# Expert loop of the MoE: earlier slot selection and row lookup, item-private copies of row index and gate, and one semaphore for trash store and scatters

A Trainium2 kernel in raw Bass, reviewed for correctness before it was run.

## The reference

~~~python
import jax, jax.numpy as jnp
from jax import lax
import numpy as np
D_MODEL = 1024
BATCH = 1
SEQ = 512
DEPTH = 1
DEC_BATCH = 8
DEC_SEQ = 1
PAST_LEN = 4096
PAGE_SIZE = 128
RET_HEADS = 4
RET_QK_DIM = D_MODEL // 16
RET_V_DIM = D_MODEL // 8
RET_WIDTH = RET_HEADS * RET_V_DIM
CHUNK = 128
ROPE_BASE = 10000.0
POOL_WINDOWS = (2, 4, 8, 16)
POOL_GROUPS = len(POOL_WINDOWS)
POOL_WIDTH = D_MODEL - RET_WIDTH
POOL_GROUP_DIM = POOL_WIDTH // POOL_GROUPS
POOL_BUF = max(POOL_WINDOWS) - 1
Q_W = RET_HEADS * RET_QK_DIM
K_W = RET_HEADS * RET_QK_DIM
V_W = RET_WIDTH
G_W = RET_WIDTH
IN_WIDTH = Q_W + K_W + V_W + G_W + POOL_WIDTH
SPLITS = [Q_W, Q_W + K_W, Q_W + K_W + V_W, Q_W + K_W + V_W + G_W]
MIX_WIDTH = RET_WIDTH + POOL_WIDTH
N_EXPERTS = 64
TOP_K = 8
N_EXPERT_GROUPS = 8
TOP_GROUPS = 4
EXPERT_DIM = D_MODEL // 4
SHARED_DIM = EXPERT_DIM
ROUTE_SCALE = 2.5
MOE_BLOCK = 1024
EPS = 1e-6
kernel_name = 'hybrid_retention_pool_moe_step'
def rmsnorm(x, g):
    xf = x.astype(jnp.float32)
    y = xf * lax.rsqrt(jnp.mean(xf * xf, axis=-1, keepdims=True) + EPS)
    return (y * g.astype(jnp.float32)).astype(x.dtype)
def rotary(x, pos):
    half = x.shape[-1] // 2
    freqs = ROPE_BASE ** (-jnp.arange(half, dtype=jnp.float32) / half)
    ang = pos[:, None] * freqs[None, :]
    cos = jnp.cos(ang)[None, :, None, :]
    sin = jnp.sin(ang)[None, :, None, :]
    x1, x2 = x[..., :half], x[..., half:]
    return jnp.concatenate([x1 * cos - x2 * sin, x1 * sin + x2 * cos], axis=-1)
def ret_log_decay():
    return jnp.log(1.0 - 2.0 ** (-5.0 - jnp.arange(RET_HEADS, dtype=jnp.float32)))
def retention_chunk(s0, q, k, v):
    c = q.shape[1]
    lg = ret_log_decay()
    idx = jnp.arange(c, dtype=jnp.float32)
    diff = idx[:, None] - idx[None, :]
    causal = diff >= 0
    dmat = jnp.where(causal[None], jnp.exp(lg[:, None, None] * jnp.where(causal, diff, 0.0)[None]), 0.0)
    scores = jnp.einsum('bihd,bjhd->bhij', q, k) * dmat[None]
    inner = jnp.einsum('bhij,bjhe->bihe', scores, v)
    cross_decay = jnp.exp(lg[None, :] * (idx[:, None] + 1.0))
    cross = jnp.einsum('bihd,bhde->bihe', q, s0) * cross_decay[None, :, :, None]
    tail_decay = jnp.exp(lg[None, :] * (c - 1.0 - idx)[:, None])
    s_new = jnp.exp(lg * c)[None, :, None, None] * s0 + jnp.einsum('bjhd,bjhe,jh->bhde', k, v, tail_decay)
    return inner + cross, s_new
def retention(q, k, v, s0, chunk):
    b, l, h, _ = q.shape
    nc = l // chunk
    def to_chunks(t):
        return jnp.moveaxis(t.reshape(b, nc, chunk, h, t.shape[-1]), 1, 0)
    def step(s, qkv):
        o, s_new = retention_chunk(s, *qkv)
        return s_new, o
    s_fin, o = lax.scan(step, s0, (to_chunks(q), to_chunks(k), to_chunks(v)))
    o = jnp.moveaxis(o, 0, 1).reshape(b, l, h, v.shape[-1])
    return o, s_fin
def pool_mix(u, buf, start, w_pool, pool_scale):
    b, l, _ = u.shape
    ext = jnp.concatenate([buf.astype(u.dtype), u], axis=1)
    extf = ext.astype(jnp.float32)
    cs = jnp.concatenate([jnp.zeros((b, 1, POOL_WIDTH), jnp.float32), jnp.cumsum(extf, axis=1)], axis=1)
    pos = start + jnp.arange(l, dtype=jnp.float32)
    hi = cs[:, POOL_BUF + 1:]
    groups = []
    for gi, w in enumerate(POOL_WINDOWS):
        sl = slice(gi * POOL_GROUP_DIM, (gi + 1) * POOL_GROUP_DIM)
        lo = cs[:, POOL_BUF + 1 - w:POOL_BUF + 1 - w + l, sl]
        cnt = jnp.minimum(pos + 1.0, float(w))
        groups.append((hi[..., sl] - lo) / cnt[None, :, None] - extf[:, POOL_BUF:, sl])
    p = jnp.stack(groups, axis=2)
    p = jnp.einsum('blgc,gcd->blgd', p, w_pool.astype(jnp.float32)).reshape(b, l, POOL_WIDTH)
    p = p * pool_scale.astype(jnp.float32)
    return p.astype(u.dtype), ext[:, -POOL_BUF:]
def mixer(h, s_ret, s_pool, start, chunk, w_in, w_out, w_pool, pool_scale):
    b, l, _ = h.shape
    proj = jnp.einsum('bld,de->ble', h, w_in)
    q, k, v, g, u = jnp.split(proj, SPLITS, axis=-1)
    pos = start + jnp.arange(l, dtype=jnp.float32)
    q = rotary(q.reshape(b, l, RET_HEADS, RET_QK_DIM).astype(jnp.float32), pos)
    k = rotary(k.reshape(b, l, RET_HEADS, RET_QK_DIM).astype(jnp.float32), pos) * (RET_QK_DIM ** -0.5)
    v = v.reshape(b, l, RET_HEADS, RET_V_DIM).astype(jnp.float32)
    o, s_new = retention(q, k, v, s_ret.astype(jnp.float32), chunk)
    mu = jnp.mean(o, axis=-1, keepdims=True)
    var = jnp.mean(jnp.square(o - mu), axis=-1, keepdims=True)
    o = ((o - mu) * lax.rsqrt(var + EPS)).reshape(b, l, RET_WIDTH)
    o = (jax.nn.silu(g.astype(jnp.float32)) * o).astype(h.dtype)
    p, buf_new = pool_mix(u, s_pool, start, w_pool, pool_scale)
    y = jnp.einsum('ble,ed->bld', jnp.concatenate([o, p], axis=-1), w_out)
    return y, s_new.astype(s_ret.dtype), buf_new.astype(s_pool.dtype)
def moe_block(t, w_router, router_bias, w_eg, w_eu, w_ed, w_sg, w_su, w_sd):
    n = t.shape[0]
    scores = jax.nn.sigmoid(jnp.dot(t.astype(jnp.float32), w_router.astype(jnp.float32)))
    biased = scores + router_bias.astype(jnp.float32)
    grp = biased.reshape(n, N_EXPERT_GROUPS, N_EXPERTS // N_EXPERT_GROUPS)
    grp_score = lax.top_k(grp, 2)[0].sum(-1)
    _, gidx = lax.top_k(grp_score, TOP_GROUPS)
    gmask = jax.nn.one_hot(gidx, N_EXPERT_GROUPS, dtype=jnp.float32).sum(1) > 0
    emask = jnp.repeat(gmask, N_EXPERTS // N_EXPERT_GROUPS, axis=-1)
    _, eidx = lax.top_k(jnp.where(emask, biased, -jnp.inf), TOP_K)
    sel = jnp.take_along_axis(scores, eidx, axis=-1)
    wts = sel / jnp.sum(sel, axis=-1, keepdims=True) * ROUTE_SCALE
    gates = jnp.einsum('tk,tke->te', wts, jax.nn.one_hot(eidx, N_EXPERTS, dtype=jnp.float32))
    hg = jnp.einsum('td,edf->tef', t, w_eg)
    hu = jnp.einsum('td,edf->tef', t, w_eu)
    a = jax.nn.silu(hg) * hu * gates.astype(t.dtype)[:, :, None]
    routed = jnp.einsum('tef,efd->td', a, w_ed)
    shared = jnp.dot(jax.nn.silu(jnp.dot(t, w_sg)) * jnp.dot(t, w_su), w_sd)
    return routed + shared
def moe(h, w_router, router_bias, w_eg, w_eu, w_ed, w_sg, w_su, w_sd):
    b, l, d = h.shape
    n = b * l
    blk = min(MOE_BLOCK, n)
    nb = -(-n // blk)
    flat = jnp.pad(h.reshape(n, d), ((0, nb * blk - n), (0, 0)))
    out = lax.map(lambda t: moe_block(t, w_router, router_bias, w_eg, w_eu, w_ed, w_sg, w_su, w_sd),
                  flat.reshape(nb, blk, d))
    return out.reshape(nb * blk, d)[:n].reshape(b, l, d)
def trunk(x, c, s_ret, s_pool, start, chunk, norm1, norm2, norm_f, w_ada, b_ada, w_in, w_out, w_pool,
          pool_scale, w_router, router_bias, w_eg, w_eu, w_ed, w_sg, w_su, w_sd):
    cs = jax.nn.silu(c)
    new_ret, new_pool = [], []
    for li in range(DEPTH):
        mod = jnp.dot(cs, w_ada[li]) + b_ada[li]
        sh1, sc1, g1, sh2, sc2, g2 = jnp.split(mod, 6, axis=-1)
        h = rmsnorm(x, norm1[li]) * (1.0 + sc1[:, None]) + sh1[:, None]
        y, r_new, p_new = mixer(h, s_ret[li], s_pool[li], start, chunk, w_in[li], w_out[li], w_pool[li], pool_scale[li])
        x = x + g1[:, None] * y
        h = rmsnorm(x, norm2[li]) * (1.0 + sc2[:, None]) + sh2[:, None]
        x = x + g2[:, None] * moe(h, w_router[li], router_bias[li], w_eg[li], w_eu[li], w_ed[li],
                                  w_sg[li], w_su[li], w_sd[li])
        new_ret.append(r_new)
        new_pool.append(p_new)
    return rmsnorm(x, norm_f), jnp.stack(new_ret), jnp.stack(new_pool)
def setup_inputs(seed: int = 0) -> dict:
    key = jax.random.key(seed)
    ks = jax.random.split(key, 28)
    f32 = jnp.float32
    def nrm(k, shape, scale):
        return jax.random.normal(k, shape, f32) * scale
    return {
        'x_prompt': nrm(ks[0], (BATCH, SEQ, D_MODEL), 1.0),
        'x_sample': nrm(ks[1], (DEC_BATCH, DEC_SEQ, D_MODEL), 1.0),
        'c_prompt': nrm(ks[2], (BATCH, D_MODEL), 1.0),
        'c_sample': nrm(ks[3], (DEC_BATCH, D_MODEL), 1.0),
        'state_ret': nrm(ks[4], (DEPTH, DEC_BATCH, RET_HEADS, RET_QK_DIM, RET_V_DIM), 1.0),
        'state_pool': nrm(ks[5], (DEPTH, DEC_BATCH, POOL_BUF, POOL_WIDTH), 1.0),
        'norm1': 1.0 + nrm(ks[6], (DEPTH, D_MODEL), 0.02),
        'norm2': 1.0 + nrm(ks[7], (DEPTH, D_MODEL), 0.02),
        'norm_f': 1.0 + nrm(ks[8], (D_MODEL,), 0.02),
        'w_ada': nrm(ks[9], (DEPTH, D_MODEL, 6 * D_MODEL), 0.02),
        'b_ada': nrm(ks[10], (DEPTH, 6 * D_MODEL), 0.02),
        'w_in': nrm(ks[11], (DEPTH, D_MODEL, IN_WIDTH), D_MODEL ** -0.5),
        'w_out': nrm(ks[12], (DEPTH, MIX_WIDTH, D_MODEL), MIX_WIDTH ** -0.5),
        'w_pool': nrm(ks[13], (DEPTH, POOL_GROUPS, POOL_GROUP_DIM, POOL_GROUP_DIM), POOL_GROUP_DIM ** -0.5),
        'pool_scale': 1.0 + nrm(ks[14], (DEPTH, POOL_WIDTH), 0.1),
        'w_router': nrm(ks[15], (DEPTH, D_MODEL, N_EXPERTS), D_MODEL ** -0.5),
        'router_bias': nrm(ks[16], (DEPTH, N_EXPERTS), 0.01),
        'w_exp_gate': nrm(ks[17], (DEPTH, N_EXPERTS, D_MODEL, EXPERT_DIM), D_MODEL ** -0.5),
        'w_exp_up': nrm(ks[18], (DEPTH, N_EXPERTS, D_MODEL, EXPERT_DIM), D_MODEL ** -0.5),
        'w_exp_down': nrm(ks[19], (DEPTH, N_EXPERTS, EXPERT_DIM, D_MODEL), EXPERT_DIM ** -0.5),
        'w_sh_gate': nrm(ks[20], (DEPTH, D_MODEL, SHARED_DIM), D_MODEL ** -0.5),
        'w_sh_up': nrm(ks[21], (DEPTH, D_MODEL, SHARED_DIM), D_MODEL ** -0.5),
        'w_sh_down': nrm(ks[22], (DEPTH, SHARED_DIM, D_MODEL), SHARED_DIM ** -0.5),
    }
def reference(x_prompt, x_sample, c_prompt, c_sample, state_ret, state_pool, norm1, norm2, norm_f,
              w_ada, b_ada, w_in, w_out, w_pool, pool_scale, w_router, router_bias, w_exp_gate,
              w_exp_up, w_exp_down, w_sh_gate, w_sh_up, w_sh_down):
    b = x_prompt.shape[0]
    zero_ret = jnp.zeros((DEPTH, b, RET_HEADS, RET_QK_DIM, RET_V_DIM), state_ret.dtype)
    zero_pool = jnp.zeros((DEPTH, b, POOL_BUF, POOL_WIDTH), state_pool.dtype)
    y_prompt, ret_p, pool_p = trunk(x_prompt, c_prompt, zero_ret, zero_pool, 0, min(CHUNK, x_prompt.shape[1]),
                                    norm1, norm2, norm_f, w_ada, b_ada, w_in, w_out, w_pool, pool_scale,
                                    w_router, router_bias, w_exp_gate, w_exp_up, w_exp_down,
                                    w_sh_gate, w_sh_up, w_sh_down)
    y_sample, ret_s, pool_s = trunk(x_sample, c_sample, state_ret, state_pool, PAST_LEN, x_sample.shape[1],
                                    norm1, norm2, norm_f, w_ada, b_ada, w_in, w_out, w_pool, pool_scale,
                                    w_router, router_bias, w_exp_gate, w_exp_up, w_exp_down,
                                    w_sh_gate, w_sh_up, w_sh_down)
    return (y_prompt, y_sample, ret_p, pool_p, ret_s, pool_s)
_drawn_inputs = setup_inputs
def setup_inputs(seed=0):
    import zlib
    import numpy as np
    out = dict(_drawn_inputs(seed))
    spreads = {}
    factors = {}
    for name, (base, spread) in spreads.items():
        noise = np.random.default_rng([zlib.crc32(name.encode()), seed]).standard_normal(out[name].shape)
        drawn = base * np.exp(spread * noise) if base else spread * noise
        out[name] = __import__('jax').numpy.asarray(drawn.astype(out[name].dtype))
    for name, factor in factors.items():
        out[name] = (out[name] * factor).astype(out[name].dtype)
    return out
~~~

## The kernel before

This version passed the check below.

Parts that the change does not touch are left out, as marked.

~~~python
from contextlib import ExitStack
import numpy as np
import concourse.bass as bass
from concourse import mybir
F32 = mybir.dt.float32
I32 = mybir.dt.int32
ALU = mybir.AluOpType
ACT = mybir.ActivationFunctionType
AX_X = mybir.AxisListType.X
ds = bass.ds
P = 128
D = 1024
KD = D // P
SEQ = 512
NS = 8
NTOK = SEQ + NS
NT = 5
ROWS = [P, P, P, P, NS]
HALF = NTOK // 2
H = 4
QK = 64
VD = 128
POOL_W = (2, 4, 8, 16)
BUF = 15
PAD = 16
NE = 64
EF = 256
EPS = 1e-6
NCH = 12
TRASH = NTOK
ARENA = 53200
MAX_OVER = 32
NITEM = NE + MAX_OVER + 8
NO_SLOT = 640
NEG = -1.0e30
C_SIZES = dict(ident=P, rope=NT * 2 * 2 * QK, dmat=H * P, qdec=2 * P, kdec=H, gam=4, icnt=4 * 16,
               tri=P, ones=P, iota=NO_SLOT + P, tok=NT * 2, trash=2, before=64, rowok=NT,
               eye8=64, psel=P, ecol=1, bvals=8, islot=40, bm=4, bmul=4)
C_AT, _at = {}, 0
# ... lines 40 to 42 left out
C_W = _at
def constants():
# ... lines 45 to 83 left out
    put("iota", np.tile(np.arange(NO_SLOT + P), (P, 1)))
# ... lines 85 to 87 left out
    put("tok", tok)
    put("trash", np.stack([-(TRASH + p), TRASH + p], 1))
    put("before", np.tile((np.arange(8)[None, :] < np.arange(8)[:, None]).reshape(1, 64), (P, 1)))
    put("rowok", (np.arange(NT)[None] * P + p[:, None]) < NTOK)
    put("eye8", np.tile(np.eye(8).reshape(1, 64), (P, 1)))
    put("psel", np.outer(p == NS, np.ones(P)))
    put("ecol", p[:, None])
    put("islot", np.tile(np.arange(40), (P, 1)))
    put("bm", np.tile(np.arange(4), (P, 1)))
    put("bmul", np.tile(128.0 * (np.arange(4) + 1), (P, 1)))
    return c
class Chain:
    def __init__(self, eng, sem, start=0):
        self.eng, self.sem, self.start, self.n = eng, sem, start, 0
    def do(self, ins):
        ins.then_inc(self.sem, 1)
        self.n += 1
    def settle(self):
        self.eng.wait_ge(self.sem, self.start + self.n)
    def link(self, ins):
        self.do(ins)
        self.settle()
def build(nc, I, O):
    ctx = ExitStack()
    with ctx:
        def sem(name):
            return ctx.enter_context(nc.semaphore(name))
        arena = ctx.enter_context(nc.sbuf_tensor("arena", [P, ARENA], F32))
        top = [0]
        names = [0]
        def view(at, shape, dt=F32, rows=P):
            n = int(np.prod(shape))
            v = arena[0:rows, at:at + n]
            if dt != F32:
# ... lines 122 to 134 left out
        CST = place(C_W)
# ... lines 136 to 144 left out
        M = place(4 * NTOK + 4 * (PAD + NTOK) + 4 * NTOK + 8 * NTOK)
        W = place(18432)
        SM = place(64)
# ... lines 148 to 162 left out
        catT = view(M + 8 * NTOK + 4 * (PAD + NTOK), (8, NTOK))
        xg = view(M, (2, D))
        xgT = [view(M + 2048 + i * 1024, (KD, P)) for i in range(2)]
        sel = [view(M + 4096 + i * 640, (NT, P)) for i in range(2)]
# ... lines 167 to 170 left out
        Y = view(M + 7424, (2, D))
# ... lines 172 to 202 left out
        def tiny(shape, dt=F32, rows=P):
            at = small[0]
            small[0] += int(np.prod(shape))
            assert small[0] <= SM + 64
            return view(at, shape, dt, rows)
# ... lines 208 to 236 left out
        gsum = view(small_route + 2744, (8,))
        over = view(small_route + 2752, (4, 40), rows=NE)
        ov_w = view(small_route + 2912, (2, 40), rows=NE)
        cnt = view(small_route + 2992, (4,), rows=NE)
        present = view(small_route + 3000, (4,), rows=NE)
        place_o = view(small_route + 3008, (4,), rows=NE)
        rt_at = CST + C_AT["rope"]
        posm = view(rt_at, (NT, NE))
        gates = view(rt_at + 320, (NT, NE))
        table = view(rt_at + 640, (2, NITEM), I32, rows=1)
        tablef = view(bcA_at, (2, NITEM), rows=1)
        npair = view(rt_at + 640 + 2 * NITEM, (4,), I32, rows=1)
        info = [view(rt_at + 856 + 15 * i, (NT, 3)) for i in range(2)]
        gidx = view(rt_at + 890, (2,), I32)
        sidx = view(rt_at + 892, (2,), I32)
        got = view(rt_at + 894, (2, 3))
        tmpi = view(rt_at + 900, (1,))
        bank = [ctx.enter_context(nc.psum_tensor(f"bank{i}", [P, 512], F32)) for i in range(8)]
        h2_dram = nc.dram_tensor("h2_rows", (NTOK, D), F32).ap()
        sums = nc.dram_tensor("moe_sums", (NTOK + P, D), F32).ap()
        s_const, s_c, s_x, s_nrm = sem("const_in"), sem("c_in"), sem("x_in"), sem("norms_in")
        s_ada = [sem(f"ada_in{i}") for i in range(2)]
        s_wgu, s_wqkv, s_wout = sem("w_gu_in"), sem("w_qkv_in"), sem("w_out_in")
        s_wpool, s_state, s_rows = sem("w_pool_in"), sem("state_in"), sem("pool_rows_in")
        s_rt, s_shw, s_nf = sem("router_in"), sem("shared_in"), sem("norm_f_in")
        s_sig_c, s_cs, s_csT, s_csTs = sem("c_sigmoid"), sem("c_silu"), sem("cT_done"), sem("cT_in_sbuf")
        s_adam, s_modv = sem("ada_products"), sem("mod_rows")
        s_ssq, s_var, s_std, s_rstd = sem("x_squares"), sem("x_var"), sem("x_std"), sem("x_rstd")
        s_bcm, s_bcs = sem("broadcast_products"), sem("broadcast_in_sbuf")
        s_hb, s_hTm, s_hTs = sem("h_rows"), sem("hT_done"), sem("hT_in_sbuf")
        s_gum, s_gsig, s_gv, s_uv = sem("gu_products"), sem("g_sigmoid"), sem("g_silu"), sem("u_in_sbuf")
        s_qkvm, s_vs, s_rot, s_kd = sem("qkv_products"), sem("v_in_sbuf"), sem("qk_rotated"), sem("k_decayed")
        s_qkT, s_kTs, s_qTz, s_qTd = sem("qkT_done"), sem("kT_in_sbuf"), sem("qT_in_sbuf"), sem("qT_decayed")
        s_scm, s_sc, s_o, s_st, s_stv = sem("scores_done"), sem("scores_decayed"), sem("o_done"), sem("state_products"), sem("state_updated")
        s_lv, s_ls, s_on, s_oT, s_cat = sem("o_var"), sem("o_std"), sem("o_normed"), sem("oT_done"), sem("cat_o")
        s_pad, s_pool, s_pm, s_pc = sem("pads"), sem("pooled"), sem("pool_products"), sem("cat_p")
        s_u8m, s_u8, s_ulm, s_ul = sem("u8_done"), sem("u8_in_sbuf"), sem("u_last_done"), sem("u_last_in_sbuf")
        s_p8, s_p8m, s_p8s = sem("p8_rows"), sem("p8T_done"), sem("p8T_in_sbuf")
        s_vd, s_qm, s_outer, s_snew = sem("v_spread"), sem("q_spread"), sem("outer_products"), sem("sample_states")
        s_store, s_h2st, s_zero = sem("stores"), [sem(f"h2_rows_stored{i}") for i in range(2)], sem("zeros")
        s_wo, s_x2, s_ssq2, s_var2, s_std2 = sem("out_products"), sem("x2"), sem("x2_squares"), sem("x2_var"), sem("x2_std")
        s_rstd2 = sem("x2_rstd")
        s_h2, s_h2T, s_h2Ts = sem("h2_rows_made"), sem("h2T_done"), sem("h2T_in_sbuf")
        s_rm, s_scr, s_msk, s_posm, s_cntm = sem("router_products"), sem("scores"), sem("chosen"), sem("slot_sums"), sem("counts")
        s_cnt, s_ovx, s_ovm, s_ov, s_ovw, s_tm, s_table = (sem(n) for n in ("counts_in_sbuf", "extra_items", "extra_before", "extra_places", "extra_rows", "table_products", "table"))
        s_sel, s_selm, s_idx, s_sidx = sem("sel_ready"), sem("sel_done"), sem("idx_ready"), sem("scatter_idx")
        s_gat = [sem(f"gathered{i}") for i in range(2)]
        s_xT, s_xTs, s_gm, s_sg, s_a = sem("xT_done"), sem("xT_in_sbuf"), sem("gate_up_done"), sem("gate_sigmoid"), sem("a_ready")
        s_aT, s_aTs, s_dm, s_ya, s_yb = sem("aT_done"), sem("aT_in_sbuf"), sem("down_done"), sem("y_left"), sem("y_right")
        s_sca, s_ysh, s_trash = sem("scattered"), [sem("shared_stored0"), sem("shared_stored1")], sem("trash_stored")
        s_guw = [sem(f"gate_up_in{i}") for i in range(2)]
        s_dnw = [sem(f"down_in{i}") for i in range(2)]
        s_yin = [sem(f"sums_in{i}") for i in range(2)]
        s_x3, s_fs, s_fv, s_fsd, s_out = (sem(n) for n in ("x3", "x3_squares", "x3_var", "x3_std", "out_rows"))
        s_ost = [sem(f"out_stored{i}") for i in range(2)]
        s_dp, s_dl, s_de = sem("vector_steps"), sem("vector_loop_steps"), sem("vector_end_steps")
        s_ap, s_pp = sem("scalar_steps"), sem("pool_steps")
        s_init, s_zero_q, s_rzero = sem("sums_set"), sem("q_zeros"), sem("scores_set")
        def tcols(t):
            return slice(t * P, t * P + ROWS[t])
        def bv(i, *dims, rows=P):
            n = int(np.prod(dims))
            v = bank[i][0:rows, 0:n]
            if len(dims) == 2:
                v = v.rearrange("p (a b) -> p a b", b=dims[1])
            elif len(dims) == 3:
                v = v.rearrange("p (a b c) -> p a b c", b=dims[1], c=dims[2])
            return v
        def wait_y_free(eng, n, before):
            if before is not None:
                eng.wait_ge(s_sca, before * 16)
            elif n >= 2:
                eng.wait_ge(s_ysh[n % 2], 16 * ((n - 2) // 2 + 1))
        def seg(n, rows):
            return mod[0:rows, n * D:(n + 1) * D]
        blk = ctx.enter_context(nc.Block())
        @blk.sync
        def _(sp):
            sp.dma_start(arena[:, CST:CST + C_W], I["consts"]).then_inc(s_const, 16)
            sp.dma_start(c_sb[0:NS, :], I["c_sample"]).then_inc(s_c, 16)
            sp.dma_start(c_sb[NS:NS + 1, :], I["c_prompt"]).then_inc(s_c, 16)
            sp.dma_start(nrm[:, 0, :], I["norm1"][0].partition_broadcast(9)).then_inc(s_nrm, 16)
            sp.dma_start(nrm[:, 1, :], I["norm2"][0].partition_broadcast(9)).then_inc(s_nrm, 16)
            wa = I["w_ada"][0].rearrange("(p k) n -> p k n", k=KD)
            for c in range(NCH):
                if c >= 2:
                    sp.wait_ge(s_adam, c - 1)
                    sp.wait_ge(s_modv, c - 1)
# ... lines 325 to 383 left out
            def load_item(w, e, par):
                if not (isinstance(w, int) and w < 2):
                    sp.wait_ge(s_gm, w - 2 + NT + 1)
                for i in range(2):
                    sp.dma_start(gu_w[par][:, :, i * EF:(i + 1) * EF].unsqueeze(1), eg[i][:, ds(e, 1)]).then_inc(s_guw[par], 16)
                if not (isinstance(w, int) and w < 2):
                    sp.wait_ge(s_dm, w - 2 + NT + 1)
                sp.dma_start(dn_w[par].unsqueeze(1), ed[:, ds(e, 1)]).then_inc(s_dnw[par], 16)
            def store_shared(n):
                sp.wait_ge(s_ya, n + 1)
                sp.wait_ge(s_yb, n + 1)
                sp.dma_start(sums[n * P:n * P + ROWS[n], :], Y[0:ROWS[n], n % 2, :]).then_inc(s_ysh[n % 2], 16)
            sp.wait_ge(s_wo, NT)
            for i in range(2):
                for w in range(2):
                    sp.dma_start(gu_w[w][:, :, i * EF:(i + 1) * EF].unsqueeze(1), eg[i][:, w:w + 1]).then_inc(s_guw[w], 16)
            sp.wait_ge(s_table, 1)
            for w in range(2):
                sp.dma_start(dn_w[w].unsqueeze(1), ed[:, w:w + 1]).then_inc(s_dnw[w], 16)
            for n in range(NT):
                store_shared(n)
            with sp.Fori(1, NE // 2 - 1) as i:
                for par in range(2):
                    load_item(i * 2 + par, i * 2 + par, par)
            sp.wait_ge(s_table, 1)
            more = sp.value_load(npair[0:1, 0:1], min_val=NE // 2 - 1, max_val=(NE + MAX_OVER - 1) // 2)
            with sp.Fori(NE // 2 - 1, more + 1) as i:
                for par in range(2):
                    e = sp.value_load(table[0:1, 0, ds(i * 2 + par, 1)], min_val=0, max_val=NE - 1)
                    load_item(i * 2 + par, e, par)
            sp.wait_ge(s_ya, more * 2 + (NT + 2))
            sp.wait_ge(s_yb, more * 2 + (NT + 2))
            sp.dma_start(bcA, I["norm_f"].partition_broadcast(P)).then_inc(s_nf, 16)
            sp.wait_ge(s_sca, more * 32 + 32)
            for t in range(NT):
                if t >= 2:
                    sp.wait_ge(s_x3, t - 1)
                sp.dma_start(yin[0:ROWS[t], t % 2, :], sums[t * P:t * P + ROWS[t], :]).then_inc(s_yin[t % 2], 16)
            for t in range(NT):
                sp.wait_ge(s_out, t + 1)
                dst = O["y_p"][0, t * P:(t + 1) * P, :] if t < 4 else O["y_s"].rearrange("b s d -> (b s) d")
                sp.dma_start(dst, yout[0:ROWS[t], t % 2, :]).then_inc(s_ost[t % 2], 16)
            sp.wait_ge(s_ost[0], 48)
            sp.wait_ge(s_ost[1], 32)
            sp.wait_ge(s_store, 16 * 8)
        @blk.gpsimd
        def _(pool):
            ch = Chain(pool, s_pp)
            pool.wait_ge(s_modv, NCH)
            for g in range(4):
                ins = pool.memset(uT[:, g, 0:PAD], 0.0)
            ins.then_inc(s_pad, 1)
            L = PAD + SEQ
# ... lines 437 to 439 left out
            pool.wait_ge(s_uv, 8)
            for g, w in enumerate(POOL_W):
                u = uT[:, g, :]
                src, step = u, 1
                for b in [wa, wb, wa, wb][:g + 1]:
                    ch.link(pool.tensor_tensor(b[:, 2 * step - 1:L], src[:, 2 * step - 1:L], src[:, step - 1:L - step], ALU.add))
                    src, step = b, step * 2
                ch.do(pool.tensor_scalar(pT[:, g, 16:SEQ], src[:, PAD + 16:L], 1.0 / w, None, ALU.mult))
                ch.link(pool.tensor_tensor(pT[:, g, 0:16], src[:, PAD:PAD + 16], icnt[:, g, :], ALU.mult))
                last = pool.tensor_tensor(pT[:, g, 0:SEQ], pT[:, g, 0:SEQ], u[:, PAD:L], ALU.subtract)
                last.then_inc(s_pool, 1)
                pool.wait_ge(s_pool, g + 1)
            pool.wait_ge(s_wo, NT)
            pool.wait_ge(s_x2, 2 * NT)
            pool.wait_ge(s_ssq2, NT)
            pool.memset(xg, 0.0).then_inc(s_zero, 1)
            pool.wait_ge(s_zero, 1)
            pool.dma_start(sums[TRASH:TRASH + P, :], xg[:, 0, :]).then_inc(s_trash, 16)
            pool.wait_ge(s_trash, 16)
            zero_reg, bound = pool.alloc_register("from_zero"), pool.alloc_register("row_bound")
            pool.reg_mov(zero_reg, 0)
            def gather(w, par):
                pool.wait_ge(s_idx, w + 1)
                if not (isinstance(w, int) and w < 2):
                    pool.wait_ge(s_xT, w - 1)
                pool.wait_ge(s_h2st[0], 48)
                pool.wait_ge(s_h2st[1], 32)
                pool.reg_add(bound, zero_reg, NTOK - 1)
                pool.indirect_dma_start(out=xg[:, par, :], out_offset=None, in_=h2_dram,
                                        in_offset=bass.IndirectOffsetOnAxis(ap=gidx[:, par:par + 1], axis=0),
                                        bounds_check=bound, oob_is_err=False).then_inc(s_gat[par], 16)
            def scatter(w, par, first=False):
                pool.wait_ge(s_sidx, w + 1)
                pool.wait_ge(s_ya, w + NT + 1)
                pool.wait_ge(s_yb, w + NT + 1)
                if not first:
                    pool.wait_ge(s_sca, w * 16)
                pool.wait_ge(s_ysh[0], 16 * 3)
                pool.wait_ge(s_ysh[1], 16 * 2)
                pool.reg_add(bound, zero_reg, NTOK + P - 1)
                pool.indirect_dma_start(out=sums, out_offset=bass.IndirectOffsetOnAxis(ap=sidx[:, par:par + 1], axis=0),
                                        in_=Y[:, (par + NT) % 2, :], in_offset=None,
                                        bounds_check=bound, oob_is_err=True,
                                        compute_op=ALU.add).then_inc(s_sca, 16)
            gather(0, 0)
            gather(1, 1)
            gather(2, 0)
            gather(3, 1)
            scatter(0, 0, first=True)
            pool.wait_ge(s_table, 1)
            more = pool.value_load(npair[0:1, 0:1], min_val=NE // 2 - 1, max_val=(NE + MAX_OVER - 1) // 2)
            with pool.Fori(1, more + 1) as i:
                gather(i * 2 + 2, 0)
                scatter(i * 2 - 1, 1)
                gather(i * 2 + 3, 1)
                scatter(i * 2, 0)
            scatter(more * 2 + 1, 1)
            for par in range(2):
                pool.wait_ge(s_gat[par], more * 16 + 32)
            pool.wait_ge(s_sca, more * 32 + 32)
        @blk.tensor
        def _(pe):
            mm = pe.matmul
            pe.wait_ge(s_const, 16)
            pe.wait_ge(s_cs, 1)
            cv = c_sb.rearrange("p (q k) -> p k q", k=KD)
            for k in range(KD):
                ins = pe.transpose(bank[0][:, k * 9:(k + 1) * 9], cv[:, k, :], ident[0:9, 0:9])
            ins.then_inc(s_csT, 1)
            pe.wait_ge(s_csTs, 1)
            for c in range(NCH):
                pe.wait_ge(s_ada[c % 2], 32 * (c // 2 + 1))
                if c >= 2:
                    pe.wait_ge(s_modv, c - 1)
                for k in range(KD):
                    ins = mm(bank[1 + c % 2][0:9, :], csT[:, k, :], ada[c % 2][:, k, :], start=(k == 0), stop=(k == KD - 1))
                ins.then_inc(s_adam, 1)
            def broadcast(n, i):
                for f in range(2):
                    if i > 0:
                        pe.wait_ge(s_bcs, 2 * (i - 1) + f + 1)
                    mm(bank[3 if f == 0 else 7][:, :], const("psel", rows=9), seg(n, 9)[:, f * 512:(f + 1) * 512],
                       start=True, stop=True).then_inc(s_bcm, 1)
            pe.wait_ge(s_modv, 4)
            broadcast(1, 0)
# ... lines 525 to 539 left out
            GB = (0, 1, 2, 6)
# ... lines 541 to 550 left out
            def qkv(t, part):
# ... lines 552 to 560 left out
                R = ROWS[t]
# ... lines 562 to 567 left out
            def qk_transposes(t):
                R = ROWS[t]
# ... lines 570 to 576 left out
            def retention_scores(t):
                pe.wait_ge(s_kTs, t + 1)
                pe.wait_ge(s_qTz, t + 1)
                for h in range(H):
                    ins = mm(bank[5][:, h * P:(h + 1) * P], kT[:, h // 2, :], qTz[:, h, :], start=True, stop=True)
                ins.then_inc(s_scm, 1)
            def retention_out(t):
# ... lines 584 to 589 left out
                for h in range(H):
                    o = bank[6][:, h * P:(h + 1) * P]
                    mm(o, scT[:, h, :], v_sb[:, t % 2, h * P:(h + 1) * P], start=True, stop=(t == 0))
                    if t >= 1:
                        ins = mm(o, qTd[:, h, :], St[:, h // 2, :], start=False, stop=True)
                pe.wait_ge(s_kd, t + 1)
                for a in range(2):
                    ins = mm(bank[7][:, a * 256:(a + 1) * 256], kd[:, a * P:(a + 1) * P],
                             v_sb[:, t % 2, a * 256:(a + 1) * 256], start=True, stop=True)
                ins.then_inc(s_o, 1)
            def o_transposes(t):
                R = ROWS[t]
# ... lines 602 to 629 left out
            for i in range(8):
# ... lines 631 to 633 left out
                for j in range(2):
                    s = 2 * s2 + j
                    ins = mm(bank[i % 2][:, j * 256:(j + 1) * 256], qk_sb[0:NS, 0, 256 + a * P:256 + (a + 1) * P],
                             vd[:, s, a * 256:(a + 1) * 256], start=True, stop=True)
                ins.then_inc(s_outer, 1)
            pe.wait_ge(s_snew, 16)
# ... lines 640 to 657 left out
            for i in range(8):
# ... lines 659 to 661 left out
                mm(bank[2 + i % 2][:, 0:HALF], w_pool[:, g, :], pT[:, g, f * HALF:(f + 1) * HALF],
                   start=True, stop=True).then_inc(s_pm, 1)
            o_transposes(4)
            pe.wait_ge(s_modv, NCH)
            def out_tile(t):
                b = 2 * (t % 2)
                R = ROWS[t]
# ... lines 669 to 675 left out
            def h2_tile(t):
                R = ROWS[t]
# ... lines 678 to 712 left out
            def a_transposes(n, R, par):
                pe.wait_ge(s_a, n + 1)
                if not (isinstance(n, int) and n == 0):
                    pe.wait_ge(s_aTs, n)
                av = act_a[0:R, par, :].rearrange("p (q k) -> p k q", k=2)
# ... lines 718 to 720 left out
            def down(n, R, par, wts):
                pe.wait_ge(s_aTs, n + 1)
                if not (isinstance(n, int) and n == 0):
                    pe.wait_ge(s_ya, n)
                    pe.wait_ge(s_yb, n)
# ... lines 726 to 730 left out
            def shared_gu(n, part):
                if part == 0:
# ... lines 733 to 735 left out
                    if n >= 2:
                        pe.wait_ge(s_a, n - 1)
                gate_up(n, [hT[:, k, tcols(n)] for k in range(KD)], sh_gu, ROWS[n], n % 2, part)
            shared_gu(0, 0)
# ... lines 740 to 752 left out
            pe.wait_ge(s_ovx, 1)
            mm(bank[7][0:NE, 384:385], const("tri", NE, rows=NE), cnt[:, 1:2], start=True, stop=True).then_inc(s_ovm, 1)
            down(0, ROWS[0], 0, sh_dn)
            shared_gu(2, 0)
            pe.wait_ge(s_ovw, 1)
            mm(bank[7][0:1, 388:428], const("ecol", rows=NE), ov_w[:, 0, :], start=True, stop=True)
            mm(bank[7][0:1, 428:468], const("ones", 1, rows=NE), ov_w[:, 1, :], start=True, stop=True)
            mm(bank[7][0:1, 468:469], cnt[:, 1:2], const("ones", 1, rows=NE), start=True, stop=True).then_inc(s_tm, 1)
            shared_gu(2, 1)
            a_transposes(1, ROWS[1], 1)
            down(1, ROWS[1], 1, sh_dn)
            def select(w, par):
                pe.wait_ge(s_sel, w + 1)
                if isinstance(w, int) and w == 0:
                    pe.wait_ge(s_table, 1)
                else:
                    pe.wait_ge(s_idx, w)
                for t in range(NT):
                    ins = mm(bank[7][:, 0:3], sel[par][:, t, :], info[par][:, t, :], start=(t == 0), stop=(t == NT - 1))
                ins.then_inc(s_selm, 1)
            def x_transposes(w, par):
                pe.wait_ge(s_gat[par], (w - par) * 8 + 16)
                if not (isinstance(w, int) and w == 0):
                    pe.wait_ge(s_xTs, w)
                transposes(xg[:, par, :], P, (4, 5), s_xT)
            def item(w, par, first=False):
                n = w + NT
                pe.wait_ge(s_xTs, w + 1)
                pe.wait_ge(s_guw[par], (w - par) * 16 + 32)
                pe.wait_ge(s_a, n - 1)
                xT = [xgT[par][:, k, :] for k in range(KD)]
                gate_up(n, xT, gu_w[par], P, (par + NT) % 2, 0)
                R = ROWS[4] if first else P
                a_transposes(n - 1, R, (par + NT - 1) % 2)
                gate_up(n, xT, gu_w[par], P, (par + NT) % 2, 1)
                x_transposes(w + 1, 1 - par)
                if first:
                    down(n - 1, R, (par + NT - 1) % 2, sh_dn)
                else:
                    pe.wait_ge(s_dnw[1 - par], w * 8 + 8 * par)
                    down(n - 1, R, (par + NT - 1) % 2, dn_w[1 - par])
                select(w + 2, par)
            shared_gu(3, 0)
            select(0, 0)
            shared_gu(3, 1)
            a_transposes(2, P, 0)
            down(2, P, 0, sh_dn)
            select(1, 1)
            shared_gu(4, 0)
            a_transposes(3, P, 1)
            shared_gu(4, 1)
            down(3, P, 1, sh_dn)
            x_transposes(0, 0)
            item(0, 0, first=True)
            item(1, 1)
            pe.wait_ge(s_table, 1)
            more = pe.value_load(npair[0:1, 0:1], min_val=NE // 2 - 1, max_val=(NE + MAX_OVER - 1) // 2)
            with pe.Fori(1, more + 1) as i:
                item(i * 2, 0)
                item(i * 2 + 1, 1)
            a_transposes(more * 2 + (NT + 1), P, 0)
            pe.wait_ge(s_dnw[1], more * 16 + 16)
            down(more * 2 + (NT + 1), P, 0, dn_w[1])
            pe.wait_ge(s_ya, more * 2 + (NT + 2))
            pe.wait_ge(s_yb, more * 2 + (NT + 2))
            pe.wait_ge(s_idx, more * 2 + 4)
            broadcast(5, 5)
        @blk.scalar
        def _(act):
            A = nc.scalar.activation
# ... lines 823 to 856 left out
            def v_copy(t):
                R = ROWS[t]
# ... lines 859 to 862 left out
            def qkT_copies(t):
                R = ROWS[t]
# ... lines 865 to 903 left out
            for t in range(NT):
                R = ROWS[t]
# ... lines 906 to 914 left out
            for t in range(NT):
                R = ROWS[t]
                A(scores[0:R, t, :], bank[6][0:R, t * NE:(t + 1) * NE], ACT.Sigmoid).then_inc(s_scr, 1)
            def gate_sigmoid(n, R, par):
                act.wait_ge(s_gm, n + 1)
                if not (isinstance(n, int) and n < 2):
                    act.wait_ge(s_a, n - 1)
                A(act_sg[0:R, par, :], bank[par][0:R, 0:EF], ACT.Sigmoid).then_inc(s_sg, 1)
            def aT_copy(n, R, par):
                act.wait_ge(s_aT, n + 1)
                if not (isinstance(n, int) and n < 2):
                    act.wait_ge(s_dm, n - 1)
                A(aT[:, par, :, 0:R], bank[6][:, 0:256].rearrange("p (k r) -> p k r", k=2)[:, :, 0:R],
                  ACT.Copy).then_inc(s_aTs, 1)
            def y_copy(n, R, par, before=None):
                act.wait_ge(s_dm, n + 1)
                wait_y_free(act, n, before)
                A(Y[0:R, par, 0:512], bank[2][0:R, :], ACT.Copy).then_inc(s_ya, 1)
            def xT_copy(w, par):
                act.wait_ge(s_xT, w + 1)
                if not (isinstance(w, int) and w < 2):
                    act.wait_ge(s_gm, w + NT - 1)
                for i in range(2):
# ... lines 938 to 954 left out
            def item(w, par, first=False):
                n = w + NT
                np_ = (par + NT) % 2
                R = NS if first else P
                aT_copy(n - 1, R, 1 - np_)
                gate_sigmoid(n, P, np_)
                xT_copy(w + 1, 1 - par)
                y_copy(n - 1, R, 1 - np_, None if isinstance(w, int) else w - 2)
            item(0, 0, first=True)
            item(1, 1)
            act.wait_ge(s_ysh[0], 16 * 3)
            act.wait_ge(s_table, 1)
            more = act.value_load(npair[0:1, 0:1], min_val=NE // 2 - 1, max_val=(NE + MAX_OVER - 1) // 2)
            with act.Fori(1, more + 1) as i:
                item(i * 2, 0)
                item(i * 2 + 1, 1)
            aT_copy(more * 2 + (NT + 1), P, 0)
            y_copy(more * 2 + (NT + 1), P, 0, more * 2)
            broadcast_copies(5, bcG)
            for t in range(NT):
                R = ROWS[t]
# ... lines 976 to 980 left out
        def _(dve):
            V = nc.vector
            TT, TS, STT = V.tensor_tensor, V.tensor_scalar, V.scalar_tensor_tensor
# ... lines 984 to 1004 left out
            def h_rows(t, scale, shift, done):
                R = ROWS[t]
# ... lines 1007 to 1024 left out
            def rotate(t):
                R = ROWS[t]
# ... lines 1027 to 1040 left out
            def o_norm_start(t):
                R = ROWS[t]
# ... lines 1043 to 1049 left out
            def o_norm_end(t):
                R = ROWS[t]
# ... lines 1052 to 1059 left out
            def gate_o(t):
                R = ROWS[t]
# ... lines 1062 to 1124 left out
            for t in range(NT):
                R = ROWS[t]
# ... lines 1127 to 1161 left out
            ch.link(TT(cmp2, other, mine, ALU.is_equal))
            ch.link(TT(cmp2, cmp2, const("before").rearrange("p (a b) -> p a b", b=8).unsqueeze(1).broadcast_to([P, NT, 8, 8]), ALU.mult))
            ch.link(TT(cmp, cmp, cmp2, ALU.add))
            ch.link(V.tensor_reduce(rank, cmp, AX_X, ALU.add))
# ... lines 1166 to 1174 left out
            TT(msk, rep, const("rowok").unsqueeze(2).broadcast_to([P, NT, NE]), ALU.mult).then_inc(s_msk, 1)
            def gated(n, R, par, gate=None):
                dve.wait_ge(s_sg, n + 1)
                if not (isinstance(n, int) and n < 2):
                    dve.wait_ge(s_aT, n - 1)
                c = loop[0]
                c.link(TT(act_t[0:R, par, :], act_sg[0:R, par, :], bank[par][0:R, 0:EF], ALU.mult))
                if gate is None:
                    ins = TT(act_a[0:R, par, :], act_t[0:R, par, :], bank[par][0:R, EF:2 * EF], ALU.mult)
                else:
                    ins = STT(out=act_a[0:R, par, :], in0=act_t[0:R, par, :], scalar=gate, in1=bank[par][0:R, EF:2 * EF],
                              op0=ALU.mult, op1=ALU.mult)
                ins.then_inc(s_a, 1)
            def y_copy(n, R, par, before=None):
                dve.wait_ge(s_dm, n + 1)
                wait_y_free(dve, n, before)
                V.tensor_copy(Y[0:R, par, 512:1024], bank[3][0:R, :]).then_inc(s_yb, 1)
            loop = [ch]
            gated(0, P, 0)
            dve.wait_ge(s_msk, 1)
            ch.link(TT(gates, scores, msk, ALU.mult))
# ... lines 1196 to 1207 left out
            V.tensor_reduce(cnt[:, 1:2], present, AX_X, ALU.add).then_inc(s_ovx, 1)
            gated(1, P, 1)
            y_copy(0, P, 0)
            dve.wait_ge(s_ovm, 1)
# ... lines 1212 to 1228 left out
            ch.do(TS(npair[:, 2:3], npair[:, 1:2], 1, None, ALU.logical_shift_right))
            for i in range(2):
                ch.do(V.tensor_copy(info[i][:, :, 0:2], tokc))
            ch.settle()
            TS(npair[:, 0:1], npair[:, 2:3], float(NE // 2 - 1), None, ALU.add).then_inc(s_table, 1)
            dve.wait_ge(s_table, 1)
            def choose(w, par, e, base):
                if not (isinstance(w, int) and w < 2):
                    dve.wait_ge(s_selm, w - 1)
                c = loop[0]
                c.do(TT(sel[par], iota[:, ds(base, P)].unsqueeze(1).broadcast_to([P, NT, P]),
                        posm[:, :, ds(e, 1)].broadcast_to([P, NT, P]), ALU.is_equal))
                V.tensor_copy(info[par][:, :, 2:3], gates[:, :, ds(e, 1)]).then_inc(s_sel, 1)
            def rows_of(w, par):
                dve.wait_ge(s_selm, w + 1)
                if not (isinstance(w, int) and w < 2):
                    dve.wait_ge(s_gat[par], (w - par) * 8)
                    dve.wait_ge(s_a, w + NT - 1)
                    dve.wait_ge(s_sidx, w - 1)
                c = loop[0]
                c.link(V.tensor_copy(got[:, par, :], bank[7][:, 0:3]))
                c.link(TS(tmpi, got[:, par, 1:2], const("trash")[:, 0:1], const("trash")[:, 1:2], ALU.mult, ALU.add))
                TT(gidx[:, par:par + 1], tmpi, got[:, par, 0:1], ALU.add).then_inc(s_idx, 1)
            def keep_rows(w, par):
                dve.wait_ge(s_idx, w + 1)
                if not (isinstance(w, int) and w < 2):
                    dve.wait_ge(s_sca, (w - 1) * 16)
                V.tensor_copy(sidx[:, par:par + 1], gidx[:, par:par + 1]).then_inc(s_sidx, 1)
            choose(0, 0, 0, 0)
            choose(1, 1, 1, 0)
            gated(2, P, 0)
            y_copy(1, P, 1)
            rows_of(0, 0)
            choose(2, 0, 2, 0)
            gated(3, P, 1)
            y_copy(2, P, 0)
            rows_of(1, 1)
            gated(4, NS, 0)
            y_copy(3, P, 1)
            def item(w, par, first=False):
                n = w + NT
                np_ = (par + NT) % 2
                gated(n, P, np_, got[:, par, 2:3])
                y_copy(n - 1, NS if first else P, 1 - np_, None if isinstance(w, int) else w - 2)
                keep_rows(w, par)
                rows_of(w + 2, par)
                if isinstance(w, int):
                    choose(w + 3, 1 - par, w + 3, 0)
                else:
                    e = dve.value_load(table[0:1, 0, ds(w + 3, 1)], min_val=0, max_val=NE - 1)
                    base = dve.value_load(table[0:1, 1, ds(w + 3, 1)], min_val=0, max_val=NO_SLOT)
                    choose(w + 3, 1 - par, e, base)
            item(0, 0, first=True)
            item(1, 1)
            more = dve.value_load(npair[0:1, 0:1], min_val=NE // 2 - 1, max_val=(NE + MAX_OVER - 1) // 2)
            dve.wait_ge(s_ysh[0], 16 * 3)
            STEPS = 8
            with dve.Fori(1, more + 1) as i:
                loop[0] = Chain(dve, s_dl, i * STEPS - STEPS)
                item(i * 2, 0)
                item(i * 2 + 1, 1)
                assert loop[0].n == STEPS, loop[0].n
            y_copy(more * 2 + (NT + 1), P, 0, more * 2)
            ch = Chain(dve, s_de)
            dve.wait_ge(s_bcs, 12)
            dve.wait_ge(s_nf, 16)
            dve.wait_ge(s_h2st[0], 48)
            dve.wait_ge(s_h2st[1], 32)
            for t in range(NT):
                R = ROWS[t]
                dve.wait_ge(s_yin[t % 2], 16 * (t // 2 + 1))
                y = yin[0:R, t % 2, :]
                ch.link(TT(y, y, bcG if t < 4 else seg(5, NS), ALU.mult))
                TT(x_sb[0:R, t, :], x_sb[0:R, t, :], y, ALU.add).then_inc(s_x3, 1)
# ... lines 1303 to 1308 left out
_INS = ["x_prompt", "x_sample", "c_prompt", "c_sample", "state_ret", "state_pool", "norm1", "norm2", "norm_f",
        "w_ada", "b_ada", "w_in", "w_out", "w_pool", "pool_scale", "w_router", "router_bias",
        "w_exp_gate", "w_exp_up", "w_exp_down", "w_sh_gate", "w_sh_up", "w_sh_down"]
_OUTS = {"y_p": (1, SEQ, D), "y_s": (NS, 1, D), "ret_p": (1, 1, H, QK, VD), "pool_p": (1, 1, BUF, 512),
         "ret_s": (1, NS, H, QK, VD), "pool_s": (1, NS, BUF, 512)}
def kernel(**inputs):
    import concourse.bacc as bacc
    from concourse.bass_utils import run_bass_kernel_spmd
    nc = bacc.Bacc("TRN2", target_bir_lowering=False, num_devices=1)
    arrays, I, O = {}, {}, {}
    for name in _INS:
        arrays[f"in_{name}"] = np.ascontiguousarray(inputs[name])
    arrays["in_consts"] = constants()
    for name in _INS + ["consts"]:
        a = arrays[f"in_{name}"]
        I[name] = nc.dram_tensor(f"in_{name}", a.shape, mybir.dt.from_np(a.dtype), kind="ExternalInput").ap()
    for name, shape in _OUTS.items():
        O[name] = nc.dram_tensor(f"out_{name}", shape, F32, kind="ExternalOutput").ap()
# ... lines 1327 to 1330 left out
~~~

## The change

The change shortens the path from choosing an expert block's tokens to gathering their rows. TensorE runs `select(w + 2, par)` right after the first half of the gate/up products, and VectorE runs `rows_of(w + 2, par)` before it gates item w, so the next gather can start earlier. To free `gidx` and `got` that early, `take_rows` copies the current item's row index and gate into `midx` and `mgate`, which the gating and the scatter index then use. The zero store into the trash rows now counts on `s_sca`, so the first scatter waits like every other one, and all `s_sca` thresholds rise by 16.

~~~diff
--- before.py
+++ after.py
@@ -250,8 +250,10 @@
         gidx = view(rt_at + 890, (2,), I32)
         sidx = view(rt_at + 892, (2,), I32)
         got = view(rt_at + 894, (2, 3))
         tmpi = view(rt_at + 900, (1,))
+        midx = view(rt_at + 901, (2,), I32)
+        mgate = view(rt_at + 903, (2,))
         bank = [ctx.enter_context(nc.psum_tensor(f"bank{i}", [P, 512], F32)) for i in range(8)]
         h2_dram = nc.dram_tensor("h2_rows", (NTOK, D), F32).ap()
         sums = nc.dram_tensor("moe_sums", (NTOK + P, D), F32).ap()
         s_const, s_c, s_x, s_nrm = sem("const_in"), sem("c_in"), sem("x_in"), sem("norms_in")
@@ -282,9 +284,9 @@
         s_sel, s_selm, s_idx, s_sidx = sem("sel_ready"), sem("sel_done"), sem("idx_ready"), sem("scatter_idx")
         s_gat = [sem(f"gathered{i}") for i in range(2)]
         s_xT, s_xTs, s_gm, s_sg, s_a = sem("xT_done"), sem("xT_in_sbuf"), sem("gate_up_done"), sem("gate_sigmoid"), sem("a_ready")
         s_aT, s_aTs, s_dm, s_ya, s_yb = sem("aT_done"), sem("aT_in_sbuf"), sem("down_done"), sem("y_left"), sem("y_right")
-        s_sca, s_ysh, s_trash = sem("scattered"), [sem("shared_stored0"), sem("shared_stored1")], sem("trash_stored")
+        s_sca, s_ysh = sem("scattered"), [sem("shared_stored0"), sem("shared_stored1")]
         s_guw = [sem(f"gate_up_in{i}") for i in range(2)]
         s_dnw = [sem(f"down_in{i}") for i in range(2)]
         s_yin = [sem(f"sums_in{i}") for i in range(2)]
         s_x3, s_fs, s_fv, s_fsd, s_out = (sem(n) for n in ("x3", "x3_squares", "x3_var", "x3_std", "out_rows"))
@@ -303,9 +305,9 @@
                 v = v.rearrange("p (a b c) -> p a b c", b=dims[1], c=dims[2])
             return v
         def wait_y_free(eng, n, before):
             if before is not None:
-                eng.wait_ge(s_sca, before * 16)
+                eng.wait_ge(s_sca, before * 16 + 16)
             elif n >= 2:
                 eng.wait_ge(s_ysh[n % 2], 16 * ((n - 2) // 2 + 1))
         def seg(n, rows):
             return mod[0:rows, n * D:(n + 1) * D]
@@ -413,9 +415,9 @@
                     load_item(i * 2 + par, e, par)
             sp.wait_ge(s_ya, more * 2 + (NT + 2))
             sp.wait_ge(s_yb, more * 2 + (NT + 2))
             sp.dma_start(bcA, I["norm_f"].partition_broadcast(P)).then_inc(s_nf, 16)
-            sp.wait_ge(s_sca, more * 32 + 32)
+            sp.wait_ge(s_sca, more * 32 + 48)
             for t in range(NT):
                 if t >= 2:
                     sp.wait_ge(s_x3, t - 1)
                 sp.dma_start(yin[0:ROWS[t], t % 2, :], sums[t * P:t * P + ROWS[t], :]).then_inc(s_yin[t % 2], 16)
@@ -453,10 +455,10 @@
             pool.wait_ge(s_x2, 2 * NT)
             pool.wait_ge(s_ssq2, NT)
             pool.memset(xg, 0.0).then_inc(s_zero, 1)
             pool.wait_ge(s_zero, 1)
-            pool.dma_start(sums[TRASH:TRASH + P, :], xg[:, 0, :]).then_inc(s_trash, 16)
-            pool.wait_ge(s_trash, 16)
+            pool.dma_start(sums[TRASH:TRASH + P, :], xg[:, 0, :]).then_inc(s_sca, 16)
+            pool.wait_ge(s_sca, 16)
             zero_reg, bound = pool.alloc_register("from_zero"), pool.alloc_register("row_bound")
             pool.reg_mov(zero_reg, 0)
             def gather(w, par):
                 pool.wait_ge(s_idx, w + 1)
@@ -467,14 +469,13 @@
                 pool.reg_add(bound, zero_reg, NTOK - 1)
                 pool.indirect_dma_start(out=xg[:, par, :], out_offset=None, in_=h2_dram,
                                         in_offset=bass.IndirectOffsetOnAxis(ap=gidx[:, par:par + 1], axis=0),
                                         bounds_check=bound, oob_is_err=False).then_inc(s_gat[par], 16)
-            def scatter(w, par, first=False):
+            def scatter(w, par):
                 pool.wait_ge(s_sidx, w + 1)
                 pool.wait_ge(s_ya, w + NT + 1)
                 pool.wait_ge(s_yb, w + NT + 1)
-                if not first:
-                    pool.wait_ge(s_sca, w * 16)
+                pool.wait_ge(s_sca, w * 16 + 16)
                 pool.wait_ge(s_ysh[0], 16 * 3)
                 pool.wait_ge(s_ysh[1], 16 * 2)
                 pool.reg_add(bound, zero_reg, NTOK + P - 1)
                 pool.indirect_dma_start(out=sums, out_offset=bass.IndirectOffsetOnAxis(ap=sidx[:, par:par + 1], axis=0),
@@ -484,9 +485,9 @@
             gather(0, 0)
             gather(1, 1)
             gather(2, 0)
             gather(3, 1)
-            scatter(0, 0, first=True)
+            scatter(0, 0)
             pool.wait_ge(s_table, 1)
             more = pool.value_load(npair[0:1, 0:1], min_val=NE // 2 - 1, max_val=(NE + MAX_OVER - 1) // 2)
             with pool.Fori(1, more + 1) as i:
                 gather(i * 2 + 2, 0)
@@ -495,9 +496,9 @@
                 scatter(i * 2, 0)
             scatter(more * 2 + 1, 1)
             for par in range(2):
                 pool.wait_ge(s_gat[par], more * 16 + 32)
-            pool.wait_ge(s_sca, more * 32 + 32)
+            pool.wait_ge(s_sca, more * 32 + 48)
         @blk.tensor
         def _(pe):
             mm = pe.matmul
             pe.wait_ge(s_const, 16)
@@ -781,8 +782,9 @@
                 pe.wait_ge(s_guw[par], (w - par) * 16 + 32)
                 pe.wait_ge(s_a, n - 1)
                 xT = [xgT[par][:, k, :] for k in range(KD)]
                 gate_up(n, xT, gu_w[par], P, (par + NT) % 2, 0)
+                select(w + 2, par)
                 R = ROWS[4] if first else P
                 a_transposes(n - 1, R, (par + NT - 1) % 2)
                 gate_up(n, xT, gu_w[par], P, (par + NT) % 2, 1)
                 x_transposes(w + 1, 1 - par)
@@ -790,9 +792,8 @@
                     down(n - 1, R, (par + NT - 1) % 2, sh_dn)
                 else:
                     pe.wait_ge(s_dnw[1 - par], w * 8 + 8 * par)
                     down(n - 1, R, (par + NT - 1) % 2, dn_w[1 - par])
-                select(w + 2, par)
             shared_gu(3, 0)
             select(0, 0)
             shared_gu(3, 1)
             a_transposes(2, P, 0)
@@ -1242,19 +1243,24 @@
             def rows_of(w, par):
                 dve.wait_ge(s_selm, w + 1)
                 if not (isinstance(w, int) and w < 2):
                     dve.wait_ge(s_gat[par], (w - par) * 8)
-                    dve.wait_ge(s_a, w + NT - 1)
-                    dve.wait_ge(s_sidx, w - 1)
                 c = loop[0]
                 c.link(V.tensor_copy(got[:, par, :], bank[7][:, 0:3]))
                 c.link(TS(tmpi, got[:, par, 1:2], const("trash")[:, 0:1], const("trash")[:, 1:2], ALU.mult, ALU.add))
                 TT(gidx[:, par:par + 1], tmpi, got[:, par, 0:1], ALU.add).then_inc(s_idx, 1)
-            def keep_rows(w, par):
+            def take_rows(w, par):
                 dve.wait_ge(s_idx, w + 1)
                 if not (isinstance(w, int) and w < 2):
-                    dve.wait_ge(s_sca, (w - 1) * 16)
-                V.tensor_copy(sidx[:, par:par + 1], gidx[:, par:par + 1]).then_inc(s_sidx, 1)
+                    dve.wait_ge(s_sidx, w - 1)
+                    dve.wait_ge(s_a, w + NT - 1)
+                c = loop[0]
+                c.do(V.tensor_copy(midx[:, par:par + 1], gidx[:, par:par + 1]))
+                c.link(V.tensor_copy(mgate[:, par:par + 1], got[:, par, 2:3]))
+            def keep_rows(w, par):
+                if not (isinstance(w, int) and w < 2):
+                    dve.wait_ge(s_sca, (w - 1) * 16 + 16)
+                V.tensor_copy(sidx[:, par:par + 1], midx[:, par:par + 1]).then_inc(s_sidx, 1)
             choose(0, 0, 0, 0)
             choose(1, 1, 1, 0)
             gated(2, P, 0)
             y_copy(1, P, 1)
@@ -1267,12 +1273,13 @@
             y_copy(3, P, 1)
             def item(w, par, first=False):
                 n = w + NT
                 np_ = (par + NT) % 2
-                gated(n, P, np_, got[:, par, 2:3])
+                take_rows(w, par)
+                rows_of(w + 2, par)
+                gated(n, P, np_, mgate[:, par:par + 1])
                 y_copy(n - 1, NS if first else P, 1 - np_, None if isinstance(w, int) else w - 2)
                 keep_rows(w, par)
-                rows_of(w + 2, par)
                 if isinstance(w, int):
                     choose(w + 3, 1 - par, w + 3, 0)
                 else:
                     e = dve.value_load(table[0:1, 0, ds(w + 3, 1)], min_val=0, max_val=NE - 1)
@@ -1281,9 +1288,9 @@
             item(0, 0, first=True)
             item(1, 1)
             more = dve.value_load(npair[0:1, 0:1], min_val=NE // 2 - 1, max_val=(NE + MAX_OVER - 1) // 2)
             dve.wait_ge(s_ysh[0], 16 * 3)
-            STEPS = 8
+            STEPS = 12
             with dve.Fori(1, more + 1) as i:
                 loop[0] = Chain(dve, s_dl, i * STEPS - STEPS)
                 item(i * 2, 0)
                 item(i * 2 + 1, 1)
~~~

## The check

The check is the build for the chip, then a run in the instruction-level simulator with its race detector on. The run must end, and the outputs must be finite and agree with the reference within bounds. The ways it can end:

A. it passes
B. a data race: two accesses to the same memory (SBUF, PSUM or DRAM) that nothing orders, a PSUM bank conflict among them
C. a semaphore race: a wait that different increments can meet, or an increment or clear that is not ordered with a wait and can change what the wait sees
D. deadlock or hang: instructions wait on each other for ever, whether the build finds the cycle, the simulator stops, or the run times out
E. NaN or inf turns up in an output or on the way
F. wrong values: finite, but they differ from the reference by more than the check allows
G. a read of memory that was never written or still holds another tile's data, or an access out of bounds
H. the build refuses the kernel: no space, an operand or instruction that the hardware rules do not allow, or a check of the builder such as low-precision accumulation
I. the chip stops the program with an error

## The review, before the run

**`s_sca` counts.** The trash store adds 16, and Pool waits for it before any scatter. `scatter(w)` waits for `w * 16 + 16`, so at most one increment is in flight.
- Items run from 0 to 2·more+1, so the total is 16 + 16(2·more+2) = more·32+48. Both final waits use that value.
- `wait_y_free` with `before = w - 2` means scatters 0..w-3 are done. Item w refills the Y slot of `n - 3`, which is exactly scatter w-3.
- For w = 2 the wait is 16, which the trash store alone meets. The shared tile in that slot is covered by `wait_ge(s_ysh[0], 16 * 3)` before the loop.
- `keep_rows` waits for `(w - 1) * 16 + 16`, so scatter w-2, the last reader of `sidx[par]`, is done.

**`got` and `gidx`, rewritten earlier.** This deserves the least trust.
- `rows_of(w + 2)` overwrites both while item w still needs its values. `take_rows` first waits for `s_idx >= w+1`, copies both, and settles both through `c.link`.
- The other reader of `gidx[par]` is gather w. The wait on `s_gat[par]` for `(w + 2 - par) * 8` is 16(i+1) for w = 2i+par, which is gather w complete.
- `tmpi` was last read by `rows_of(w + 1)`. `select(w + 2)` waits for `s_idx >= w+2` before raising `s_selm`, so the order holds through TensorE.

**`midx` and `mgate`.**
- `mgate[par]` was last read by `gated(n - 2)`, and the wait `s_a >= w+NT-1` covers it.
- `midx[par]` was last read by `keep_rows(w - 2)`, and `s_sidx >= w-1` covers it.
- Reads after writes are covered by the link in `take_rows`, so dropping the `s_idx` wait from `keep_rows` is safe.

**Bank 7.** `select(w + 2)` overwrites columns 0:3, read by `rows_of(w + 1)`, and waits for its `s_idx`. The open gate/up group is in another bank. `shared_gu(3, 0); select(0, 0); shared_gu(3, 1)` already had this interleaving. The final `broadcast(5, 5)` waits for `more * 2 + 4`, the last lookup.

**`sel` and `info`.** `choose(w + 3)` waits for `s_selm >= w+2`, which is select w+1, the last reader of that parity.

**Deadlock.**
- TensorE item w now needs `s_sel >= w+3` in its middle. That comes from `choose(w + 2)` at the end of VectorE item w-1.
- That item needs `down(n - 2)`, in TensorE item w-1, and scatter w-3.
- VectorE item w then waits for `select(w + 2)`, which needs only the first half of gate/up, `s_xTs >= w+1` and work of earlier items.
- Pool issues gather k before scatter k-3. Scatter w-3 follows gather w, whose index was made in VectorE item w-2. No cycle appears.
- In the first items, gather 3 stands before scatter 0 and needs `rows_of(3)` in item 1. Item 1 does not wait for scatter 0; `keep_rows(2)` is the first that does.

**Earlier gathers.** Gather w+2 can start sooner, but it still waits for `s_xT >= w+1`, so `xg[par]` has been transposed. TensorE observed gather w on the same semaphore before that.

**Chain length.** Each item has 2 steps in `take_rows`, 2 in `rows_of`, 1 in `gated` and 1 in `choose`. Two items make 12, as `STEPS = 12` says.

**Space and types.** `midx` takes words 901–902 and `mgate` 903–904. `tmpi` ends at 900, and the rope region has 5·2·2·64 = 1280 words. The neighbouring words were already reused in the passing version. Both new views are written before they are read. The int32 indices are small enough to survive VectorE's fp32 arithmetic exactly. The `[P, 1]` gate keeps its value and shape.

**Left over.** `s_trash` has no remaining use in the visible lines. The arithmetic on the data is unchanged.

Chances: A 0.88, B 0.04, C 0.02, D 0.02, E 0.005, F 0.015, G 0.005, H 0.01, I 0.005.
Forecast: A

## The result

The version passed the check.

## Which parts matter

Each of these was run through the same check:

- the change without its part at lines 1252 to 1285 (from `def keep_rows(w, par):`) of the kernel before: failed with a data race ("RaceCondition: Single-core race (core 0) / WRITE(arena) without proper synchronization with prior op READ(arena) which is DVE instruction #319, but this WRITE is only synchronized with DVE instructions through #318. / Prior Instruction I-2674 : DVE TensorScalarPtr wait:S[vector_steps]>=183 out=[dt.float32@arena_set+30802:[[53200, 128], [1, 256]]] in=[dt.float32@arena_set+30290:[[53200, 128], [1, 256]], dt.float32@arena_set+1024:[[53200, 128], [1, 1]], dt.float32@bank1_set+256:[[512, 128], [1, 256]]] op0=AluOpType.mult reverse0=False op1=AluOpType.mult re")

## Why

**Index and gate, now overwritten earlier.** `rows_of(w + 2, par)` rewrites `got[:, par, :]` and `gidx[:, par:par + 1]` before item w is gated. In the old kernel two waits in `rows_of` guarded this: `s_a >= w + NT - 1` held it until `gated` had read the gate, and `s_sidx >= w - 1` until `keep_rows` had read the index.

The change removes both waits and removes those readers. `take_rows` copies the values into `midx` and `mgate`, and its closing `c.link` waits for both copies. `gated` then reads `mgate` and `keep_rows` reads `midx`. The remaining reader of `gidx`, the gather, is covered by `dve.wait_ge(s_gat[par], (w - par) * 8)`.

The run without lines 1252 to 1285 decides this place. It had the shortened `rows_of` with the old `keep_rows` and old `item`. The reported read takes its scalar at `arena_set+1024` and reads `bank1_set+256`.
- `ident` fills 128 words, so `got[:, 0, 2:3]` lies at 128 + 896 = 1024 if CST starts at 0.
- Bank 1 is `np_` for par 0, and `vector_steps` is the chain used before the loop.

Together these point to the gate read in `item(0, 0)`. The write is not printed; `rows_of(2, 0)` copying into `got` is the write in the code that fits. Its old wait, `s_a >= 2 + 5 - 1 = 6`, is exactly the increment of `gated(5)`. With both waits gone, nothing in the printed lines gives that order: `select(2, 0)` sits in TensorE's item 0, whose waits there reach only `s_a` 4 or 5.

**The moved waits.** In `take_rows`, `s_sidx >= w - 1` protects `midx[par]` from `keep_rows(w - 2)`, and `s_a >= w + NT - 1` protects `mgate[par]` from `gated(n - 2)`. Neither was dropped in a run. For `mgate` the same order also follows from `y_copy(n - 2)` in VectorE's item w-1: its `s_dm` wait needs `down(n - 2)`, which follows `a_transposes(n - 2)` and so `s_a >= n - 1`.

**Counts on `s_sca`.** The trash store brings 16, and Pool waits for it before any scatter. Scatter w waits for `w * 16 + 16`, so increments come one at a time. With 2·more + 2 scatters the total is more·32 + 48, as both final waits say. In `keep_rows`, `(w - 1) * 16 + 16` means that scatter w-2 has finished reading `sidx[par]`. The old `(w - 1) * 16` would now be one scatter short. The run with the part left out also had that old number, but it stopped on the other race, so the effect is not shown.

**Earlier `select`.** It overwrites bank 7 columns 0:3 only after `s_idx >= w + 2`, when `rows_of(w + 1)` has read them. In TensorE code order it follows the first half of gate/up for item w. VectorE's `rows_of(w + 2)` waits for it. The `s_sel` it needs comes from `choose(w + 2)`, in VectorE's item w-1. That item needs `down(n - 2)`, earlier in TensorE's order, and scatter w-3, which follows gather w in Pool's order. Gather w's index is made in VectorE's item w-2, so no cycle closes.

**Step count.** Each item makes 2 + 2 + 1 + 1 chain steps, so a trip makes 12. Keeping `STEPS = 8` would trip `assert loop[0].n == STEPS` at build (not run).

**Not settled.** The other parts were not left out one at a time, so only the whole pass speaks for the thresholds, the new place of `select` and the two moved waits. No timing is shown.

## On a chip

No run on a chip is shown, and the pass says nothing about whether the gathers really start sooner. The Trainium skill's DMA page says that an accumulating DMA reads its destination and writes it later with nothing holding the bytes between, so on a chip the sums rest on the one-at-a-time scatter waits; by the code those counts are right.

## The review in hindsight

The forecast was right. The deciding step was under "`got` and `gidx`, rewritten earlier", called the place of least trust: `take_rows` "copies both, and settles both through `c.link`", followed by a check of the other reader, the gather. The run with a part left out raced on what fits that very gate word.

One gap is real. The review never said that `rows_of` had lost its `s_a` and `s_sidx` waits, nor which reader each had guarded. It mentioned these conditions only as guards of `mgate` and `midx`. Pairing each removed wait with the reader it had protected, `gated` for `got` and `keep_rows` for `gidx`, and showing that this reader now uses the copy, would have made the argument complete. The semaphore totals, the chain count of 12 and the code-order argument about deadlock agree with the pass.

## What to carry to other kernels

When a change removes a wait, name the reader that the wait protected and find what protects it now; here the answer was a settled private copy, and without the copy the detector reported a race. The detector asks for that order between two instructions on VectorE too: if the write is the one named above, the left-out run reported a later VectorE write against an earlier VectorE read, with the write ordered against VectorE only through the instruction before that read. When a copy replaces a shared buffer, give the copy its own reuse waits. When a semaphore gains one more increment at the start, recompute every threshold on it.
